# A change to a kernel

A Trainium2 kernel in raw Bass. Each change is traced through the code before it is run; then its result is given, and at the end why.

## The inputs

From the reference program:

~~~python
D_MODEL = 1024
BATCH = 1
SEQ = 512
DEPTH = 1
GRID_W = 64
CTX_LEN = 256
D_MIX = D_MODEL
D_FOURIER = D_MIX // 2
FOURIER_GROUPS = 4
FOURIER_GD = D_FOURIER // FOURIER_GROUPS
D_RG = D_MIX - D_FOURIER
RG_HEADS = 8
RG_HD = D_RG // RG_HEADS
D_IN = D_FOURIER + 2 * D_RG
CONV_W = 4
CONV_PAD_LO = 2
CONV_PAD_HI = CONV_W - 1 - CONV_PAD_LO
RG_C = 8.0
N_EXPERTS = 32
TOP_K = 4
D_FF = D_MODEL
SWIGLU_LIMIT = 7.0
SWIGLU_ALPHA = 1.702
MOE_BLOCK = 256
N_MOD = 6
EPS = 1e-6
kernel_name = 'hybrid_fourier_rglru_moe_dit'
_drawn_inputs = setup_inputs
def setup_inputs(seed: int = 0) -> dict:
    key = jax.random.key(seed)
    ks = jax.random.split(key, 32)
    def nrm(k, shape, scale):
        return jax.random.normal(k, shape, jnp.float32) * scale
    u = jax.random.uniform(ks[14], (DEPTH, 2, D_RG), jnp.float32, 0.9, 0.999)
    a0 = u ** (1.0 / RG_C)
    rg_lam = jnp.log(a0) - jnp.log1p(-a0)
    return {
        'x': nrm(ks[0], (BATCH, SEQ, D_MODEL), 1.0),
        'c': nrm(ks[1], (BATCH, D_MODEL), 1.0),
        'ctx': nrm(ks[2], (BATCH, CTX_LEN, D_MODEL), 1.0),
        'c_ctx': nrm(ks[3], (D_MODEL,), 1.0),
        'w_mod': nrm(ks[4], (DEPTH, D_MODEL, N_MOD * D_MODEL), 0.5 * D_MODEL ** -0.5),
        'b_mod': nrm(ks[5], (DEPTH, N_MOD * D_MODEL), 0.02),
        'g_norm_mix': 1.0 + nrm(ks[6], (DEPTH, D_MODEL), 0.02),
        'g_norm_ffn': 1.0 + nrm(ks[7], (DEPTH, D_MODEL), 0.02),
        'w_in': nrm(ks[8], (DEPTH, D_MODEL, D_IN), D_MODEL ** -0.5),
        'w_fourier': nrm(ks[9], (DEPTH, FOURIER_GROUPS, FOURIER_GD, FOURIER_GD), FOURIER_GD ** -0.5),
        'conv_w': nrm(ks[10], (DEPTH, CONV_W, D_RG), CONV_W ** -0.5),
        'conv_b': nrm(ks[11], (DEPTH, D_RG), 0.02),
        'rg_w_a': nrm(ks[12], (DEPTH, 2, RG_HEADS, RG_HD, RG_HD), RG_HD ** -0.5),
        'rg_b_a': nrm(ks[13], (DEPTH, 2, D_RG), 0.02),
        'rg_w_x': nrm(ks[15], (DEPTH, 2, RG_HEADS, RG_HD, RG_HD), RG_HD ** -0.5),
        'rg_b_x': nrm(ks[16], (DEPTH, 2, D_RG), 0.02),
        'rg_lam': rg_lam,
        'g_out_fourier': 1.0 + nrm(ks[17], (DEPTH, D_FOURIER), 0.02),
        'g_out_rg': 1.0 + nrm(ks[18], (DEPTH, D_RG), 0.02),
        'w_out': nrm(ks[19], (DEPTH, D_MIX, D_MODEL), D_MIX ** -0.5),
        'w_router': nrm(ks[20], (DEPTH, D_MODEL, N_EXPERTS), D_MODEL ** -0.5),
        'b_router': nrm(ks[21], (DEPTH, N_EXPERTS), 0.01),
        'w_gate_up': nrm(ks[22], (DEPTH, N_EXPERTS, D_MODEL, 2 * D_FF), D_MODEL ** -0.5),
        'b_gate_up': nrm(ks[23], (DEPTH, N_EXPERTS, 2 * D_FF), 0.01),
        'w_down': nrm(ks[24], (DEPTH, N_EXPERTS, D_FF, D_MODEL), D_FF ** -0.5),
        'b_down': nrm(ks[25], (DEPTH, N_EXPERTS, D_MODEL), 0.01),
        'g_final': 1.0 + nrm(ks[26], (D_MODEL,), 0.02),
    }
def setup_inputs(seed=0):
    import zlib
    import numpy as np
    out = dict(_drawn_inputs(seed))
    spreads = {}
    factors = {'g_norm_mix': 5.076,
     'g_norm_ffn': 3.339,
     'rg_b_a': 8.0,
     'rg_b_x': 8.0,
     'g_out_fourier': 6.766,
     'g_out_rg': 7.54,
     'b_router': 21.202,
     'b_gate_up': 22.649,
     'b_down': 64.0,
     'g_final': 7.827}
    for name, (base, spread) in spreads.items():
        noise = np.random.default_rng([zlib.crc32(name.encode()), seed]).standard_normal(out[name].shape)
        drawn = base * np.exp(spread * noise) if base else spread * noise
        out[name] = jnp.asarray(drawn.astype(out[name].dtype))
    for name, factor in factors.items():
        out[name] = (out[name] * factor).astype(out[name].dtype)
    return out
~~~

## The kernel

This version passes the check below. Parts that the changes do not touch are left out, as marked.

~~~python
import numpy as np
import concourse.bass as bass
from concourse import mybir
from contextlib import ExitStack
F32 = mybir.dt.float32
F32R = mybir.dt.float32r
BF16 = mybir.dt.bfloat16
I32 = mybir.dt.int32
U32 = mybir.dt.uint32
ALU = mybir.AluOpType
ACT = mybir.ActivationFunctionType
AX = mybir.AxisListType
P = 128
D = 1024
KD = D // P
NL, NC = 512, 256
TL, TC = NL // P, NC // P
DF = 512
DR = 512
GT = DF // P
RT = DR // P
GRID_W = 64
TAPS, PAD_LO = 4, 2
NE, TOPK = 32, 4
FF = 1024
CH = 512
EPS = 1e-6
LIMIT, ALPHA = 7.0, 1.702
RG_C = 8.0
CG = 2
M = P // CG
HF = FF // 2
GW = HF // CG
YW = D // CG
NS = (NL * TOPK - 1) // M
NI = NE + NS
CK = 2
NCH = 12
NGU = 8
NW = 4
NR = 16
OUT_OF_RANGE = 4096
KB = 1024
COLS = {}
_at = 0
for _name, _n in (("c", KD), ("c_ctx", KD), ("g_mix", KD), ("b_shift", KD), ("b_scale", KD),
                  ("conv_w", TAPS * RT), ("conv_b", RT), ("b_a", 2 * RT), ("b_x", 2 * RT),
                  ("lam", 2 * RT), ("g_f", GT), ("g_r", RT)):
    COLS[_name] = (_at, _at + _n)
    _at += _n
NCOL = _at
CST = {}
# ... lines 53 to 57 left out
NCST = _at
def serpentine_order():
    t = np.arange(NL).reshape(NL // GRID_W, GRID_W)
    t[1::2] = t[1::2, ::-1]
    return t.reshape(-1)
def constants():
    p = np.arange(P)
    c = np.zeros((P, NCST), np.float32)
    def put(name, a):
        c[:, CST[name][0]:CST[name][1]] = a
    put("ident", np.eye(P))
    ang = 2 * np.pi * ((p[:, None] * p[None]) % P) / P
    put("cd", np.cos(ang) / np.sqrt(P))
    put("neg_sd", -np.sin(ang) / np.sqrt(P))
    put("ones", 1.0)
    put("slot", p[None] % M)
    put("before", (p[:, None] < p[None]).astype(np.float32))
    put("expert", np.arange(NE)[None])
    put("expert_of_row", np.where((p // NE % CG)[:, None] == np.arange(CG), (p % NE)[:, None], -1))
    put("part", (p // M)[:, None])
    put("index", p[:, None])
    put("eps", EPS)
    put("single", np.arange(NE)[None] + 0.513)
    put("edge", np.array([-1, *range(M, NL, M)])[None])
    put("token", np.stack([np.tile(p[:, None], (1, TL)), np.tile(P * np.arange(TL) - OUT_OF_RANGE, (P, 1))], 2).reshape(P, 2 * TL))
    n = serpentine_order()
    half = n[0:NL // 2]
    ang = 2 * np.pi * ((half[:, None] * n[None]) % NL) / NL
    dft = np.stack([np.cos(ang), np.sin(ang)])
    dft[1, 0] = 1 - 2 * (n % 2)
    return c, (dft / np.sqrt(NL)).astype(np.float32)
def build(nc, x, ctx, w_mod, b_mod, w_in, w_fourier, rg_w_a, rg_w_x, w_out, w_router, b_router,
          wgu, bias_rows, wd, g_norm_ffn, g_final, cols, cst, dft, out):
    h_dram = nc.dram_tensor("h_rows", (NL, D), F32, kind="Internal").ap()
    y_dram = nc.dram_tensor("out_parts", (NL * CG, YW), F32, kind="Internal").ap()
    with ExitStack() as stack:
        base = 16512
        RING = base
        SLOT = [RING + 16 * KB * i for i in range(6)]
        ZA = RING + 96 * KB
        ZB = ZA + 24 * KB
        ZD = ZB + 22 * KB
        ZX = ZD + 32 * KB
        SM = ZX + 16 * KB
        SBUF_END = 229344
        def at(name, shape, off, dt=F32):
            return nc.alloc_sbuf_tensor_at(name, shape, dt, offset=off)
        small_at = [SM]
        def small(name, shape, dt=F32):
            n = int(np.prod(shape[1:])) * mybir.dt.size(dt)
            t = at(name, shape, small_at[0], dt)
            small_at[0] += -(-n // 32) * 32
            assert small_at[0] <= SBUF_END, name
            return t
        ps = stack.enter_context(nc.psum_tensor("ps", [P, 8, 512], F32))
        def sem(name):
            return stack.enter_context(nc.semaphore(name))
        wm_first = [at("wm_0", [P, 2, 2 * D], ZD), at("wm_1", [P, 2, 2 * D], ZD + 16 * KB),
                    at("wm_2", [P, 2, 2 * D], SLOT[3]), at("wm_3", [P, 2, 2 * D], SLOT[4])]
        wm_rest = [at("wm_a", [P, KD, CH], ZD), at("wm_b", [P, KD, CH], ZD + 16 * KB)]
        x_in = at("x_in", [P, TL, D], ZX)
        c_in = at("c_in", [P, TC, D], ZB)
        xs_c = at("xs_c", [P, TC, D], ZB + 8 * KB)
        junk = at("junk", [P, D], ZB + 16 * KB)
        wf = at("wf", [P, GT, P], ZB + 20 * KB)
        xs_l = at("xs_l", [P, TL, D], SLOT[5])
        win = [at(f"win_{i}", [P, KD, CH], SLOT[(4, 1, 2)[i]]) for i in range(3)]
        hT_l = at("hT_l", [P, KD, NL], ZA)
        hT_c = at("hT_c", [P, KD, NC], ZA + 16 * KB)
        hT_l_hi = at("hT_l_hi", [P, KD, NL], SLOT[0], F32R)
        hT_l_lo = at("hT_l_lo", [P, KD, NL], ZA, F32R)
        hT_c_hi = at("hT_c_hi", [P, KD, NC], SLOT[5], F32R)
        hT_c_lo = at("hT_c_lo", [P, KD, NC], ZA + 16 * KB, F32R)
        win_hi = [at(f"win_hi_{i}", [P, KD, P], SLOT[3] + 4 * KB * i, F32R) for i in range(4)]
        win_lo = [at(f"win_lo_{i}", [P, KD, CH], SLOT[(4, 1, 2)[i]], F32R) for i in range(3)]
        gnf = at("gnf", [P, D], SLOT[5] + 12 * KB)
        bc = at("bc", [P, 4, D], ZX)
        mod_rows = at("mod_rows", [2, 2 * D], ZB)
        fold = [at("f_even", [P, GT, NL // 2], SLOT[5]), at("f_odd", [P, GT, NL // 2], SLOT[5] + 4 * KB)]
        upper = at("f_upper", [P, GT, NL // 2], SLOT[5] + 8 * KB)
        dft_sb = at("dft_sb", [P, 2, TL // 2, NL], SLOT[4])
        Y = at("Y", [P, 2, TL // 2, DF], ZA)
        catF = at("catF", [P, GT, NL], SLOT[5])
        NX = PAD_LO + NC + 1 + PAD_LO + NL + 1
        LAT0 = NC + 3
        xp = [at(f"xp_{i}", [P, NX], ZB + 3200 * i) for i in range(2)]
        cv = at("cv", [P, NX - 3], ZB + 6400)
        NB = NC + NL
        xc = at("xc", [P, RT, NB], ZB + 9600)
        gelu = at("gelu", [P, RT, NL], ZA + 16 * KB)
        Am = at("Am", [P, 2, RT, NB], SLOT[0])
        Um = at("Um", [P, 2, RT, NB], SLOT[1] + 8 * KB)
        Rm = at("Rm", [P, RT, NB], SLOT[3])
        Qm = [at(f"Qm_{i}", [P, NB], ZB + 3200 * i) for i in range(2)]
        sqF = at("sqF", [P, GT, NL], ZB + 9600)
        wo = [at("wo_f", [P, GT, D], ZD), at("wo_r", [P, RT, D], ZD + 16 * KB)]
        wo_r_hi = at("wo_r_hi", [P, 2, RT, CH], SLOT[0], F32R)
        wo_r_lo = at("wo_r_lo", [P, RT, D], ZD + 16 * KB, F32R)
        catR = [at("catR_hi", [P, RT, NL], ZA + 16 * KB, F32R), at("catR_lo", [P, 2, RT, NB], SLOT[1] + 8 * KB, F32R)]
        xl = at("xl", [P, TL, D], ZA)
        Fb = at("Fb", [P, TL, D], SLOT[4])
        h_sb = at("h_sb", [P, TL, D], SLOT[4])
        hT2 = [at(f"hT2_{i}", [P, KD, P], SLOT[5] + 4 * KB * i) for i in range(2)]
        junk2 = at("junk2", [P, D], SLOT[5] + 8 * KB)
        RA = ZX
        lg = at("lg", [P, TL, NE], RA)
        ex = at("ex", [P, TL, NE], RA + 512)
        msk = at("msk", [P, TL, NE], RA + 1536)
        gts = at("gts", [P, TL, NE], RA + 2048)
        gtr = at("gtr", [P, TL, NE], RA + 2560)
        mskb = at("mskb", [P, TL, NE], RA + 3072, BF16)
        gtb = at("gtb", [P, TL, NE], RA + 3328, BF16)
        m8 = at("m8", [P, TL, 8], RA + 3584)
        i8 = at("i8", [P, TL, 8], RA + 3712, U32)
        if8 = at("if8", [P, TL, 8], RA + 3840)
        rs8 = at("rs8", [P, 8], RA + 4480)
        chosen = at("chosen", [P, TL, NE, TOPK], RA + 9 * KB)
        lgT = at("lgT", [NE, NL], RA + 5 * KB)
        tokb = at("tokb", [P, 2 * TL], RA + 4 * KB, BF16)
        blocks = at("blocks", [NE, 1], RA + 4640)
        ends = at("ends", [NE, 1], RA + 4672)
        many, n_many, n_single, at_many, at_single, own = [at(n, [NE, NE], RA + 10 * KB + 128 * i)
            for i, n in enumerate(("many", "n_many", "n_single", "at_many", "at_single", "own"))]
        edges = at("edges", [NE, NL // M], RA + 11 * KB)
        keys = at("keys", [NE, NE], RA + 4704)
        later = at("later", [NE, NE], RA + 4832)
        place = at("place", [NE, 4], RA + 4960)
        active = at("active", [NE, NI], RA + 7 * KB)
        table = at("table", [NE, 3 * NI + 2 * NE + 1], RA + 8 * KB)
        ring = at("ring", [P, NR, CK, 2, HF], SLOT[0])
        window = [at(f"window_{i}", [P, CK, 2, HF], w) for i, w in enumerate((ZD, ZD + 8 * KB, ZD + 16 * KB, ZD + 24 * KB))]
        xg = at("xg", [P, D], ZB + 16 * KB)
        bias_raw = at("bias_raw", [P, 3 * CH], ZB + 14 * KB)
        bias_w = at("bias_w", [P, 3 * CH], ZB + 8 * KB, F32R)
        gfin = at("gfin", [P, D], ZX + 8 * KB)
        osb = at("osb", [P, YW], ZB + 20 * KB)
        gb = at("gb", [P, GW], ZX)
        ub = at("ub", [P, GW], ZX + 1 * KB)
        sg = at("sg", [P, GW], ZX + 2 * KB)
        ab = at("ab", [P, GW], ZX + 3 * KB)
        aT = at("aT", [P, 2, GW // P, P], ZX + 4 * KB)
        xT = at("xT", [P, KD, M], ZB + 14 * KB)
        y_sb = at("y_sb", [P, TL, D], SLOT[0])
        o_sb = at("o_sb", [P, TL, D], SLOT[2])
        junk3 = at("junk3", [P, D], SLOT[3])
        wbd_at = small_at[0]
        wbd = small("wbd", [P, 2, 2 * RT, P])
        csb = small("csb", [P, NCST])
        pc = small("pc", [P, NCOL])
        MM = at("MM", [P, GT, 2, P], SLOT[5] + 12 * KB)
        csil = small("csil", [P, KD, 2])
        sh = small("sh", [P, KD, 2])
        sc = small("sc", [P, KD, 2])
        ss = small("ss", [P, 6])
        nsp = small("nsp", [P, 3, 2 * RT])
        sp_t = small("sp_t", [P, 6, 2 * RT])
        rsf = small("rsf", [P, 4, TL])
        wr = small("wr", [P, KD, NE])
        br = small("br", [P, NE])
        beforeb = small("beforeb", [P, P], BF16)
        onesb = small("onesb", [P, P], BF16)
        small_at[0], keep = wbd_at, small_at[0]
        posm = small("posm", [P, TL, NE])
        meta = small("meta", [P, TL, NE, 5], BF16)
        item_e = small("item_e", [P, NI + 2])
        item_o = small("item_o", [P, NI + 2])
        item_i = small("item_i", [P, NI + 2], I32)
        item_p = small("item_p", [P, NI + 1], I32)
        order_i = small("order_i", [P, NE], I32)
        before_i = small("before_i", [P, NE], I32)
        n_items = small("n_items", [P, 1], I32)
        sel = small("sel", [P, TL, P], BF16)
        metab = small("metab", [P, TL, 5], BF16)
        pick = small("pick", [P, P], F32R)
        msb = small("msb", [P, 5])
        idx_n = small("idx_n", [P, 1], I32)
        idx_h = small("idx_h", [P, 1], I32)
        idx_c = small("idx_c", [P, 1], I32)
        table_kept = small("table_kept", [P, 1])
        gate_n = small("gate_n", [P, 1])
        gate_h = small("gate_h", [P, 1])
        assert small_at[0] <= wbd_at + 8 * KB
        small_at[0] = keep
        def col(name):
            a, b = COLS[name]
            return pc[:, a:b]
        def const(name):
            a, b = CST[name]
            return csb[:, a:b]
# ... lines 247 to 254 left out
        names = """ld_cols ld_cst ld_wf ld_ctx ld_x ld_wm0 ld_wm1 ld_wm2 ld_wm3 ld_win0 ld_win1 ld_win2 ld_wbd
            ld_zm0 ld_zm1 ld_bc ld_gnf ld_wo0 ld_wo1 ld_wr ld_bias dve_step act_step
            bias_hi csil_ready mod_done mod_copied mod_turned zeroed t_done t_by_act t_by_dve
            root_in film_ready bf_ready ssq_in xs_ready hl_by_act hl_by_dve
            hc_hi hc_t hc_lo hl_t win_hi_ready win_lo_ready mm_done mm_copied xr_done xr_copied conv_done
            gr_done gelu_done f_done f_upper f_copied gate_mm sig_done z_ready z_done bc_ready y_done y_copied
            dft_done sqF_ready cf_copied ssf_done sp_ready ix_ready a_ready th_ready q_ready w_ready root_ready
            rg_ready sqr_ready ssr_done root_heads rsf_ready catR_hi_ready catR_lo_ready
            wo_hi_ready wo_lo_ready pf_done pf_copied pr_done pr_read x2_ready ssq_ffn rt_ffn lg_copied
            h_ready h_stored blocks_ready begin_done ended_ready items_done ht_done ht_copied lg_done
            tok_picked tok_done m8_ready ex_ready mask_ready pos_done table_ready xg_zero bias_ready
            gate_free lg_turned dve_u slot_used moved_a moved_b meta_done at_done xt_done
            bias_used held g_ready act_ready sel_ready idx_ready cur_ready pick_ready s_sig aT_ready
            xT_ready o_copied gathered scattered ssq_out
            rt_out out_ready stored"""
        S = {n: sem(n) for n in names.split()}
        w_ld = [sem(f"w_loaded_{c}") for c in range(NCH)]
        def load_chunk(sp, c, e, p):
            s = bass.ds((p * NCH + c) & (NR - 1), 1)
            src = wgu[e, c, :, :] if c < NGU else wd[e, c - NGU, :, :]
            sp.dma_start(ring[:, s, :, :, :].rearrange("p s k g n -> p (s k g n)"), src).then_inc(w_ld[c], 16)
        def ring_chunk(c, p):
            return ring[:, bass.ds((p * NCH + c) & (NR - 1), 1), :, :, :].rearrange("p s k g n -> p (s k) g n")
        WBD_ZERO, BC_ZERO, EDGES_ZERO = 1, 2, 3
        ROW_SUMS = (0, 1, 4, 5, 6, 7)
        CHUNKS_A, CHUNKS_B = (0, 1, 2, 3, 4, 5, 8, 9), (6, 7, 10, 11)
        def wait_moved(eng, c, item):
            if c in CHUNKS_A:
                eng.wait_ge(S["moved_a"], len(CHUNKS_A) * item + CHUNKS_A.index(c) + 1)
            else:
                eng.wait_ge(S["moved_b"], len(CHUNKS_B) * item + CHUNKS_B.index(c) + 1)
        def pair(i):
            return ps[:, 2 * i:2 * i + 2, :].rearrange("p b n -> p (b n)")
        TC_U, TU = KD // 2, KD // 2 + KD
        def T_unit(u):
            if u < TC_U:
                return hT_c[:, 2 * u:2 * u + 2, :].rearrange("p k n -> p (k n)")
            return hT_l[:, u - TC_U, :]
        def lg_bank(t):
            return 2 if t == TL - 1 else 0
        def fourier_pair(t):
            return pair((2, 3, 1, 2)[t])
        def win_tile(j):
            i = (1, 2, 0)[j // 4]
            cols_j = slice((j % 4) * P, (j % 4 + 1) * P)
            return win[i][:, :, cols_j], win_hi[j % 4], win_lo[i][:, :, cols_j]
        block = stack.enter_context(nc.Block())
        @block.sync
        def _(sp):
            def load(dst, src, name, n=16):
                sp.dma_start(dst, src).then_inc(S[name], 16)
            load(pc[:, :], cols, "ld_cols")
            load(csb[:, :], cst, "ld_cst")
            load(c_in[:, :, :], rows(ctx), "ld_ctx")
            load(x_in[:, :, :], rows(x), "ld_x")
            for i in range(4):
                load(wm_first[i][:, :, :], wm_v[:, 2 * i:2 * i + 2, 0:2 * D], f"ld_wm{i}")
            load(win[1][:, :, :], win_v[:, :, CH:2 * CH], "ld_win1")
            load(wf[:, :, :], w_fourier.rearrange("g i j -> i g j"), "ld_wf")
            sp.wait_ge(S["zeroed"], BC_ZERO)
            load(bc[0:1, :, :].rearrange("p a d -> p (a d)"), b_mod[2 * D:6 * D].partition_broadcast(1), "ld_bc")
            for i in range(8):
                if i < 2:
                    sp.wait_ge(S["mod_done"], i + 1)
                else:
                    sp.wait_ge(S["z_ready"], i - 1)
                load(wm_rest[i % 2][:, :, :], wm_v[:, :, (4 + i) * CH:(5 + i) * CH], f"ld_zm{i % 2}")
                if i == 1:
                    load(win[2][:, :, :], win_v[:, :, 2 * CH:3 * CH], "ld_win2")
                    sp.wait_ge(S["zeroed"], WBD_ZERO)
                    for a, w in enumerate((rg_w_a, rg_w_x)):
                        v = w.rearrange("d (t s) i j -> s i (d t) j", s=2)
                        for h in range(2):
                            load(wbd[64 * h:64 * h + 64, a, :, 64 * h:64 * h + 64], v[h], "ld_wbd")
                if i == 2:
                    sp.wait_ge(S["mod_done"], 4)
                    load(win[0][:, :, :], win_v[:, :, 0:CH], "ld_win0")
                    load(wr[:, :, :], w_router.rearrange("(k p) e -> p k e", p=P), "ld_wr")
                    load(br[0:NE, 0:1], b_router.rearrange("(e o) -> e o", o=1), "ld_wr")
            sp.wait_ge(S["z_ready"], 7)
            load(wo[0][:, :, :], wo_v[:, 0:4, :], "ld_wo0")
            sp.wait_ge(S["f_done"], GT)
            load(dft_sb[:, 0, :, :], dft[0].rearrange("(m p) n -> p m n", p=P), "ld_wf")
            load(dft_sb[:, 1, :, :], dft[1].rearrange("(m p) n -> p m n", p=P), "ld_wf")
            sp.wait_ge(S["y_done"], 4)
            load(gnf[:, :], g_norm_ffn.partition_broadcast(P), "ld_gnf")
            sp.wait_ge(S["z_ready"], 8)
            load(wo[1][:, :, :], wo_v[:, 4:8, :], "ld_wo1")
            sp.wait_ge(S["dft_done"], GT)
            load(xl[:, :, :], rows(x), "ld_x")
            sp.wait_ge(S["ssf_done"], 1)
            load(bias_raw[:, :], bias_rows, "ld_bias")
            def store_h(t):
                sp.wait_ge(S["h_ready"], t + 1)
                sp.dma_start(h_dram[t * P:(t + 1) * P, :], h_sb[:, t, :]).then_inc(S["h_stored"], 16)
            sp.wait_ge(S["pf_done"], TL)
            load_chunk(sp, 6, 0, 0)
            load_chunk(sp, 7, 0, 0)
            store_h(0)
            store_h(1)
            sp.wait_ge(S["pr_done"], TL)
            for c in range(4):
                load_chunk(sp, c, 0, 0)
            store_h(2)
            store_h(3)
            load_chunk(sp, 4, 0, 0)
            load_chunk(sp, 5, 0, 0)
            sp.wait_ge(S["lg_done"], TL)
            load_chunk(sp, 10, 0, 0)
            load_chunk(sp, 11, 0, 0)
            sp.wait_ge(S["h_stored"], 16 * TL)
            sp.wait_ge(S["gathered"], 16)
            load_chunk(sp, 8, 0, 0)
            load_chunk(sp, 9, 0, 0)
            sp.wait_ge(S["table_ready"], 1)
            n = sp.value_load(n_items[0:1, 0:1], min_val=NE, max_val=NI)
            def last_item_ahead_of(i):
                return sp.value_load(before_i[0:1, bass.ds(i, 1)], min_val=0, max_val=NI)
            def load_expert(i, ahead, ahead_of_last):
                e = sp.value_load(order_i[0:1, bass.ds(i, 1)], min_val=0, max_val=NE - 1)
                for c in range(NCH):
                    if c >= NR - NCH:
                        wait_moved(sp, c - (NR - NCH), ahead)
                    elif ahead_of_last is not None:
                        wait_moved(sp, c + 2 * NCH - NR, ahead_of_last)
                    sp.nop(nofuse=True)
                    sp.wait_ge(w_ld[c], 16 * i)
                    sp.nop(nofuse=True)
                    load_chunk(sp, c, e, i)
            sp.wait_ge(S["scattered"], 16)
            load_expert(1, last_item_ahead_of(1), None)
            with sp.Fori(2, NE) as i:
                last = last_item_ahead_of(i - 1)
                load_expert(i, last_item_ahead_of(i), last)
            load(gfin[:, :], g_final.partition_broadcast(P), "ld_gnf")
            sp.wait_ge(S["gathered"], 16 * (n + 1))
            sp.wait_ge(S["scattered"], 16 * (n + 2))
            for t in range(TL):
                sp.dma_start(y_sb[:, t, :], y_dram.rearrange("(n j) d -> n (j d)", j=CG)[t * P:(t + 1) * P, :]).then_inc(S[f"ld_wm{t}"], 16)
            for t in range(TL):
                sp.wait_ge(S["out_ready"], t + 1)
                sp.dma_start(out[t * P:(t + 1) * P, :], o_sb[:, t, :]).then_inc(S["stored"], 16)
            sp.wait_ge(S["stored"], 16 * TL)
        @block.gpsimd
        def _(pool):
            nc.gpsimd.memset(wbd[:, :, :, :], 0.0).then_inc(S["zeroed"], 1)
            pool.wait_ge(S["ld_cst"], 16)
            nc.gpsimd.tensor_copy(beforeb[:, :], const("before"))
            nc.gpsimd.tensor_copy(onesb[:, :], ones).then_inc(S["bf_ready"], 1)
            pool.wait_ge(S["xs_ready"], TC + TL)
            nc.gpsimd.memset(bc[:, :, :], 0.0).then_inc(S["zeroed"], 1)
            def win_part(j):
                pool.wait_ge(S["win_hi_ready"], j + 1)
                raw, hi, lo = win_tile(j)
                nc.gpsimd.tensor_tensor(lo, raw, hi[:, :, :].bitcast(F32), ALU.subtract).then_inc(S["win_lo_ready"], 1)
            for j in range(4):
                win_part(j)
            pool.wait_ge(S["film_ready"], 1)
            for i in range(2):
                nc.gpsimd.memset(xp[i][:, 0:PAD_LO], 0.0)
                nc.gpsimd.memset(xp[i][:, PAD_LO + NC:PAD_LO + NC + 3], 0.0)
                last = nc.gpsimd.memset(xp[i][:, NX - 1:NX], 0.0)
            last.then_inc(S["zeroed"], 1)
            for k in range(KD):
                pool.wait_ge(S["hc_hi"], k + 1)
                nc.gpsimd.tensor_scalar(hT_c[:, k, :], hT_c[:, k, :], sc[:, k, 1:2], sh[:, k, 1:2], ALU.mult, ALU.add).then_inc(S["hc_t"], 1)
            for k in range(KD):
                pool.wait_ge(S["hc_t"], k + 1)
                last = nc.gpsimd.tensor_tensor(hT_c_lo[:, k, :], hT_c[:, k, :], hT_c_hi[:, k, :].bitcast(F32), ALU.subtract)
            last.then_inc(S["hc_lo"], 1)
            for j in range(4, 12):
                win_part(j)
            for n in range(2 * RT):
                d, t = n // RT, n % RT
                pool.wait_ge(S["a_ready"], n + 1)
                if n == 0:
                    pool.wait_ge(S["conv_done"], RT)
                if n >= 2:
                    pool.wait_ge(S["w_ready"], n - 1)
                nc.gpsimd.tensor_tensor(Qm[n % 2][:, :], Am[:, d, t, :], Am[:, d, t, :], ALU.mult).then_inc(S["q_ready"], 1)
            def wo_part(n):
                pool.wait_ge(S["wo_hi_ready"], n + 1)
                nc.gpsimd.tensor_tensor(wo_r_lo[:, :, n * CH:(n + 1) * CH], wo[1][:, :, n * CH:(n + 1) * CH],
                                        wo_r_hi[:, n, :, :].bitcast(F32), ALU.subtract).then_inc(S["wo_lo_ready"], 1)
# ... lines 439 to 450 left out
            def gather():
                pool.indirect_dma_start(xg[0:M, :], None, h_dram, bass.IndirectOffsetOnAxis(ap=idx_n[0:M, 0:1], axis=0),
                                        bounds_check=last_row, oob_is_err=False).then_inc(S["gathered"], 16)
# ... lines 454 to 473 left out
                        pool.nop(nofuse=True)
                        gather()
                    with pool.If(b == n):
                        scatter(b)
        @block.scalar
        def _(act):
            A = nc.scalar.activation
            def copy_sums(j0, j1):
                for j in range(j0, j1):
                    i = ROW_SUMS[j]
                    act.wait_ge(S["z_done"], j + 1)
                    A(bc[:, i // 2, (i % 2) * CH:(i % 2 + 1) * CH], ps[:, 2 + i % 2, :], ACT.Copy).then_inc(S["bc_ready"], 1)
            def root_heads(i):
                act.wait_ge(S[("ssf_done", "ssr_done")[i]], 1)
                A(rsf[:, 2 + i, :], ps[:, 0, TL * i:TL * (i + 1)], ACT.Sqrt, bias=const("eps"), scale=1.0 / DF).then_inc(S["root_heads"], 1)
            def copy_fourier(t):
                act.wait_ge(S["pf_done"], t + 1)
                A(Fb[:, t, :], fourier_pair(t), ACT.Copy, scale=rsf[:, 0, t:t + 1]).then_inc(S["pf_copied"], 1)
            act.wait_ge(S["ld_cols"], 16)
            a0 = COLS["c"][0]
            A(sp_t[:, 0:2, :].rearrange("p a b -> p (a b)"), pc[:, a0:a0 + 2 * KD], ACT.Sigmoid).then_inc(S["act_step"], 1)
            def norm(t0, t1, src, name):
                act.wait_ge(S[name], 16)
                for t in range(t0, t1):
                    if t:
                        act.wait_ge(S["ssq_in"], t)
                    A(junk[:, :], src[:, t - t0, :], ACT.Square, accum_out=ss[:, t:t + 1]).then_inc(S["ssq_in"], 1)
                act.wait_ge(S["ssq_in"], t1)
                A(ss[:, t0:t1], ss[:, t0:t1], ACT.Sqrt, bias=const("eps"), scale=1.0 / D).then_inc(S["root_in"], 1)
            act.wait_ge(S["ld_cst"], 16)
            norm(0, TC, c_in, "ld_ctx")
            norm(TC, TC + TL, x_in, "ld_x")
            def evac_T(u):
                act.wait_ge(S["t_done"], u + 1)
                A(T_unit(u), ps[:, u % 4, :], ACT.Copy).then_inc(S["t_by_act"], 1)
            for u in range(0, TU, 2):
                evac_T(u)
            def win_part(j):
                if j % 4 == 0:
                    act.wait_ge(S[f"ld_win{(1, 2, 0)[j // 4]}"], 16)
                if j == 0:
                    act.wait_ge(S["mod_done"], 3)
                if j >= 4:
                    act.wait_ge(S[("xr_done", "gr_done")[j // 4 - 1]], j % 4 + 1)
                raw, hi, lo = win_tile(j)
                A(hi[:, :, :], raw, ACT.Copy).then_inc(S["win_hi_ready"], 1)
            for j in range(4):
                win_part(j)
            act.wait_ge(S["film_ready"], 1)
            act.wait_ge(S["t_by_dve"], TU // 2)
            act.wait_ge(S["t_by_act"], TU // 2)
            for k in range(KD):
                A(hT_l_hi[:, k, :], hT_l[:, k, :], ACT.Identity, bias=sh[:, k, 0:1], scale=sc[:, k, 0:1]).then_inc(S["hl_by_act"], 1)
            for k in range(KD):
                A(hT_c_hi[:, k, :], hT_c[:, k, :], ACT.Identity, bias=sh[:, k, 1:2], scale=sc[:, k, 1:2]).then_inc(S["hc_hi"], 1)
            act.wait_ge(S["zeroed"], EDGES_ZERO)
            for t in range(RT):
                act.wait_ge(S["xr_done"], t + 1)
                if t >= 2:
                    act.wait_ge(S["conv_done"], t - 1)
                A(xp[t % 2][:, PAD_LO:PAD_LO + NC], ps[:, t % 2, 0:NC], ACT.Copy)
                A(xp[t % 2][:, NC + 5:NC + 5 + NL], ps[:, 2 + t % 2, :], ACT.Copy).then_inc(S["xr_copied"], 1)
                win_part(4 + t)
            for t in range(RT):
                act.wait_ge(S["gr_done"], t + 1)
                win_part(8 + t)
                A(gelu[:, t, :], ps[:, 4 + t, :], ACT.Gelu_apprx_tanh).then_inc(S["gelu_done"], 1)
            act.wait_ge(S["sp_ready"], 1)
            A(sp_t[:, 2, :], sp_t[:, 1, :], ACT.Exp, scale=-1.0).then_inc(S["sp_ready"], 1)
            for g in range(GT):
                act.wait_ge(S["f_done"], g + 1)
                A(upper[:, g, :], ps[:, 4 + g, NL // 2:], ACT.Copy).then_inc(S["f_upper"], 1)
            for d in range(2):
                for t in range(RT):
                    n = 2 * (RT * d + t)
                    act.wait_ge(S["gate_mm"], n + 1)
                    if d == 1 and t == 0:
                        act.wait_ge(S["root_ready"], RT)
                        act.wait_ge(S["ix_ready"], 2 * RT)
                    A(Rm[:, t, :], pair(n % 2)[:, NC:NC + NB], ACT.Sigmoid,
                      bias=pc[:, COLS["b_a"][0] + RT * d + t:COLS["b_a"][0] + RT * d + t + 1]).then_inc(S["sig_done"], 1)
                    act.wait_ge(S["gate_mm"], n + 2)
                    A(Um[:, d, t, :], pair((n + 1) % 2)[:, NC:NC + NB], ACT.Sigmoid,
                      bias=pc[:, COLS["b_x"][0] + RT * d + t:COLS["b_x"][0] + RT * d + t + 1]).then_inc(S["sig_done"], 1)
                if d == 0:
                    act.wait_ge(S["sp_ready"], 3)
                for t in range(RT):
                    m = RT * d + t
                    act.wait_ge(S["sig_done"], 2 * m + 1)
                    A(Am[:, d, t, :], Rm[:, t, :], ACT.Exp, scale=nsp[:, 0, m:m + 1]).then_inc(S["a_ready"], 1)
                for t in range(RT):
                    m = RT * d + t
                    act.wait_ge(S["a_ready"], m + 1)
                    A(Rm[:, t, :], Rm[:, t, :], ACT.Tanh, scale=nsp[:, 1, m:m + 1]).then_inc(S["th_ready"], 1)
                if d == 1:
                    act.wait_ge(S["ix_ready"], 3 * RT)
                    for g in range(GT):
                        act.wait_ge(S["dft_done"], g + 1)
                        A(sqF[:, g, :], ps[:, 4 + g, :], ACT.Square).then_inc(S["sqF_ready"], 1)
                    for g in range(GT):
                        A(catF[:, g, :], ps[:, 4 + g, :], ACT.Copy, scale=pc[:, COLS["g_f"][0] + g:COLS["g_f"][0] + g + 1]).then_inc(S["cf_copied"], 1)
                    copy_sums(0, 2)
                for t in range(RT):
                    m = RT * d + t
                    act.wait_ge(S["w_ready"], m + 1)
                    A(Rm[:, t, :], Rm[:, t, :], ACT.Sqrt).then_inc(S["root_ready"], 1)
            root_heads(0)
            copy_sums(2, len(ROW_SUMS))
            act.wait_ge(S["rsf_ready"], 1)
            copy_fourier(0)
            copy_fourier(1)
            for t in range(RT):
                act.wait_ge(S["rg_ready"], t + 1)
                A(Um[:, 1, t, NC:], Um[:, 0, t, NC:], ACT.Square).then_inc(S["sqr_ready"], 1)
                A(catR[0][:, t, :], Um[:, 0, t, NC:], ACT.Copy, scale=pc[:, COLS["g_r"][0] + t:COLS["g_r"][0] + t + 1]).then_inc(S["catR_hi_ready"], 1)
            copy_fourier(2)
            copy_fourier(3)
            act.wait_ge(S["ld_bias"], 16)
            A(bias_w[:, :], bias_raw[:, :], ACT.Copy).then_inc(S["bias_hi"], 1)
            root_heads(1)
            act.wait_ge(S["rsf_ready"], 2)
            def square_x2(t):
                act.wait_ge(S["x2_ready"], t + 1)
                if t:
                    act.wait_ge(S["ssq_ffn"], t)
                A(junk2[:, :], xl[:, t, :], ACT.Square, accum_out=ss[:, t:t + 1]).then_inc(S["ssq_ffn"], 1)
            def root_x2(t):
                act.wait_ge(S["ssq_ffn"], t + 1)
                A(rsf[:, 3, t:t + 1], ss[:, t:t + 1], ACT.Sqrt, bias=const("eps"), scale=1.0 / D).then_inc(S["rt_ffn"], 1)
            def copy_hT2(t):
                act.wait_ge(S["ht_done"], 2 * t + 2)
                if t >= 2:
                    act.wait_ge(S["lg_done"], t - 1)
                A(hT2[t % 2][:, :, :].rearrange("p k n -> p (k n)"), pair(2 + t % 2), ACT.Copy).then_inc(S["ht_copied"], 1)
            for t in range(TL - 1):
                square_x2(t)
                root_x2(t)
            copy_hT2(0)
            act.wait_ge(S["ht_done"], 4)
            A(sh[:, :, 0], ps[:, 1, 256:256 + KD], ACT.Copy)
            copy_hT2(1)
            square_x2(3)
            root_x2(3)
            copy_hT2(2)
            copy_hT2(3)
            act.wait_ge(S["m8_ready"], 1)
            for t in range(TL):
                last = A(ex[:, t, :], lg[:, t, :], ACT.Exp, bias=rs8[:, t:t + 1])
            last.then_inc(S["ex_ready"], 1)
            for c in range(NW):
                act.wait_ge(w_ld[c], 16)
                A(window[c][:, :, :, :], ring_chunk(c, 0), ACT.Copy).then_inc(S["moved_a"], 1)
            def copy_aT(h, b):
                act.wait_ge(S["at_done"], 2 * b + 1 + h)
                A(aT[:, h, :, :].rearrange("p i n -> p (i n)"), ps[:, 3, h * GW:(h + 1) * GW], ACT.Copy).then_inc(S["aT_ready"], 1)
            def sigmoid(h, b):
                act.wait_ge(S["g_ready"], 2 * b + 1 + h)
                A(sg[:, :], gb[:, :], ACT.Sigmoid, scale=ALPHA).then_inc(S["s_sig"], 1)
            def move(c, p, b):
                act.wait_ge(w_ld[c], 16 * p + 16)
                act.wait_ge(S["slot_used"], NCH * b + c - NW + 1)
                act.nop(nofuse=True)
                A(window[c % NW][:, :, :, :], ring_chunk(c, p), ACT.Copy).then_inc(S["moved_b"], 1)
            act.wait_ge(S["table_ready"], 1)
            n = act.value_load(n_items[0:1, 0:1], min_val=NE, max_val=NI)
            with act.Fori(0, NI) as b:
                with act.If(b < n):
                    p = act.value_load(item_p[0:1, bass.ds(b, 1)], min_val=0, max_val=NE - 1)
                    A(table_kept[:, :], ones[:, 0:1], ACT.Sigmoid)
                    sigmoid(0, b)
                    move(6, p, b)
                    move(7, p, b)
                    copy_aT(0, b)
                    sigmoid(1, b)
                    move(10, p, b)
                    copy_aT(1, b)
                    move(11, p, b)
            def square_out(t):
                act.wait_ge(S[f"ld_wm{t}"], 32)
                if t:
                    act.wait_ge(S["ssq_out"], t)
                A(junk3[:, :], y_sb[:, t, :], ACT.Square, accum_out=ss[:, t:t + 1]).then_inc(S["ssq_out"], 1)
            def root_out(t):
                act.wait_ge(S["ssq_out"], t + 1)
                A(rsf[:, 1, t:t + 1], ss[:, t:t + 1], ACT.Sqrt, bias=const("eps"), scale=1.0 / D).then_inc(S["rt_out"], 1)
            for t in range(TL):
                square_out(t)
                root_out(t)
        @block.vector
        def _(dve):
            V = nc.vector
            steps = [0]
            def link(ins):
                steps[0] += 1
                ins.then_inc(S["dve_step"], 1)
                dve.wait_ge(S["dve_step"], steps[0])
# ... lines 670 to 676 left out
            def norm(t0, t1, i, src, dst):
                dve.wait_ge(S["root_in"], i + 1)
                link(V.reciprocal(ss[:, t0:t1], ss[:, t0:t1]))
                for t in range(t0, t1):
                    V.tensor_scalar(dst[:, t - t0, :], src[:, t - t0, :], ss[:, t:t + 1], None, ALU.mult).then_inc(S["xs_ready"], 1)
            def evac_T(u):
                dve.wait_ge(S["t_done"], u + 1)
                V.tensor_copy(T_unit(u), ps[:, u % 4, :]).then_inc(S["t_by_dve"], 1)
# ... lines 685 to 707 left out
            for s in range(2):
                last = V.tensor_copy(MM[:, :, s, :], ps[:, 6 + s, :].rearrange("p (g j) -> p g j", g=GT))
            last.then_inc(S["mm_copied"], 1)
            def z_chunk(i):
# ... lines 712 to 714 left out
                W, Z = wm_rest[i % 2], bc[:, i // 2, (i % 2) * CH:(i % 2 + 1) * CH]
# ... lines 716 to 722 left out
            for t in range(RT):
# ... lines 724 to 727 left out
                X = xp[t % 2]
# ... lines 729 to 747 left out
            link(V.scalar_tensor_tensor(q_, q_, 2.0, s_, ALU.mult, ALU.add))
            V.tensor_scalar(nsp[:, 0, :], q_, -RG_C, None, ALU.mult)
            V.tensor_scalar(nsp[:, 1, :], q_, RG_C, None, ALU.mult).then_inc(S["sp_ready"], 1)
            z_chunk(RT + 2)
            def f_fold(g0, g1):
# ... lines 753 to 764 left out
            def y_copy(i):
                dve.wait_ge(S["y_done"], i + 1)
                last = V.tensor_copy(Y[:, i // 2, i % 2, :], ps[:, 4 + i, :])
                if i == 2:
                    link(last)
                    last = V.tensor_copy(Y[0:1, 1, 0, :], ps[0:1, 2, :])
                last.then_inc(S["y_copied"], 1)
            def ix(d):
                for t in range(RT):
                    dve.wait_ge(S["sig_done"], 2 * (RT * d + t) + 2)
                    V.tensor_tensor(Um[:, d, t, :], Um[:, d, t, :], xc[:, t, :], ALU.mult).then_inc(S["ix_ready"], 1)
            def weigh(d):
                for t in range(RT):
                    m = RT * d + t
                    dve.wait_ge(S["q_ready"], m + 1)
                    dve.wait_ge(S["th_ready"], m + 1)
                    V.scalar_tensor_tensor(Rm[:, t, :], Qm[m % 2][:, :], 1.0, Rm[:, t, :], ALU.add, ALU.mult).then_inc(S["w_ready"], 1)
            def drive(d):
                for t in range(RT):
                    m = RT * d + t
                    dve.wait_ge(S["root_ready"], m + 1)
                    V.tensor_tensor(Um[:, d, t, :], Um[:, d, t, :], Rm[:, t, :], ALU.mult).then_inc(S["ix_ready"], 1)
            def scan(d):
                for t in range(RT):
                    a, u = Am[:, d, t, :], Um[:, d, t, :]
                    if t == 0:
                        dve.wait_ge(S["ix_ready"], 2 * RT * (d + 1))
                        if d == 1:
                            dve.wait_ge(S["a_ready"], 2 * RT)
                    if d == 0:
                        link(V.tensor_tensor_scan(u[:, 0:NC], a[:, 0:NC], u[:, 0:NC], 0.0, ALU.mult, ALU.add))
# ... lines 796 to 815 left out
            def rstd_heads(i):
                dve.wait_ge(S["root_heads"], i + 1)
                V.reciprocal(rsf[:, i, :], rsf[:, 2 + i, :]).then_inc(S["rsf_ready"], 1)
# ... lines 819 to 830 left out
            def gated_fourier(t):
                dve.wait_ge(S["pf_copied"], t + 1)
                link(V.tensor_tensor(Fb[:, t, :], Fb[:, t, :], bc[:, 0, :], ALU.mult))
                link(V.tensor_tensor(xl[:, t, :], xl[:, t, :], Fb[:, t, :], ALU.add))
            def residual(t):
                dve.wait_ge(S["pr_done"], t + 1)
                V.scalar_tensor_tensor(Fb[:, t, :], pair(1 + t % 3), rsf[:, 1, t:t + 1], bc[:, 0, :], ALU.mult, ALU.mult).then_inc(S["pr_read"], 1)
                dve.wait_ge(S["pr_read"], t + 1)
                V.tensor_tensor(xl[:, t, :], xl[:, t, :], Fb[:, t, :], ALU.add).then_inc(S["x2_ready"], 1)
            def ffn_norm(t):
                dve.wait_ge(S["rt_ffn"], t + 1)
                link(V.reciprocal(rsf[:, 3, t:t + 1], rsf[:, 3, t:t + 1]))
                V.scalar_tensor_tensor(h_sb[:, t, :], xl[:, t, :], rsf[:, 3, t:t + 1], bc[:, 2, :], ALU.mult, ALU.mult).then_inc(S["h_ready"], 1)
            def move(c, p):
                dve.wait_ge(w_ld[c], 16 * p + 16)
                V.tensor_copy(window[c % NW][:, :, :, :], ring_chunk(c, p)).then_inc(S["moved_a"], 1)
# ... lines 847 to 861 left out
            def pick_slots(b, e):
                return V.scalar_tensor_tensor(sel[:, :, :], const("slot").unsqueeze(1).to_broadcast([P, TL, P]),
                                              item_o[:, bass.ds(b, 1)], posm[:, :, bass.ds(e, 1)].to_broadcast([P, TL, P]),
                                              ALU.add, ALU.is_equal)
            def pick_meta(e):
                return V.tensor_copy(metab[:, :, :], meta[:, :, bass.ds(e, 1), :].rearrange("p t e s -> p t (e s)"))
            def pick_tokens(b, e):
                pick_meta(e)
                pick_slots(b, e).then_inc(S["sel_ready"], 1)
            def pick_expert(b):
                V.tensor_scalar(pick[:, :].rearrange("p (j m) -> p j m", j=CG), const("expert_of_row").unsqueeze(2).to_broadcast([P, CG, M]),
                                item_e[:, bass.ds(b, 1)], None, ALU.is_equal).then_inc(S["pick_ready"], 1)
            def gates_of_rows(v):
                dve.wait_ge(S["meta_done"], v)
                V.tensor_copy(msb[:, :], ps[:, 7, 0:5]).then_inc(S["gate_free"], 1)
                dve.wait_ge(S["gate_free"], v)
                V.tensor_reduce(gate_n[:, :], msb[:, 2:5], AX.X, ALU.add)
            def hold_numbers(v):
                V.scalar_tensor_tensor(idx_h[:, :], idx_n[:, :], float(CG), const("part"), ALU.mult, ALU.add)
                V.tensor_copy(gate_h[:, :], gate_n[:, :]).then_inc(S["held"], 1)
                dve.wait_ge(S["held"], v)
            def numbers(v):
                gates_of_rows(v)
                V.scalar_tensor_tensor(idx_n[:, :], msb[:, 0:1], float(OUT_OF_RANGE), msb[:, 1:2], ALU.add, ALU.add).then_inc(S["idx_ready"], 1)
            def logits(t0, t1):
                V.tensor_scalar(lgT[:, t0 * P:t1 * P], ps[0:NE, lg_bank(t0), t0 * P:t1 * P], br[0:NE, 1:2], None, ALU.add).then_inc(S["lg_copied"], 1)
# ... lines 888 to 915 left out
            def gates():
                dve.wait_ge(S["ex_ready"], 1)
                link(V.tensor_tensor(ex[:, :, :], ex[:, :, :], msk[:, :, :], ALU.mult))
                link(V.tensor_reduce(rs8[:, 4:4 + TL], ex[:, :, :], AX.X, ALU.add))
                link(V.reciprocal(rs8[:, 4:4 + TL], rs8[:, 4:4 + TL]))
                link(V.tensor_tensor(gts[:, :, :], ex[:, :, :], rs8[:, 4:4 + TL].unsqueeze(2).to_broadcast([P, TL, NE]), ALU.mult))
            def split_gates():
                link(V.tensor_copy(meta[:, :, :, 2], gts[:, :, :]))
                link(V.tensor_tensor(gtr[:, :, :], gts[:, :, :], meta[:, :, :, 2], ALU.subtract))
                link(V.tensor_copy(meta[:, :, :, 3], gtr[:, :, :]))
                link(V.tensor_tensor(gts[:, :, :], gtr[:, :, :], meta[:, :, :, 3], ALU.subtract))
                link(V.tensor_copy(meta[:, :, :, 4], gts[:, :, :]))
# ... lines 928 to 986 left out
            def shift_rows(v):
                dve.wait_ge(S["xt_done"], v)
                V.tensor_tensor(xT[:, :, :], ps[:, 4, :].rearrange("p (k m) -> p k m", k=KD), shift_col.to_broadcast([P, KD, M]), ALU.add
                                ).then_inc(S["xT_ready"], 1)
# ... lines 991 to 1011 left out
                    def second(c):
                        dve.wait_ge(S["slot_used"], NCH * b + c - NW + 1)
                        move(c, p)
                    def first_of_next(c):
                        dve.wait_ge(S["slot_used"], NCH * b + NCH + c - NW + 1)
                        move(c, p_next)
# ... lines 1018 to 1040 left out
            def scaled(t):
                dve.wait_ge(S["rt_out"], t + 1)
                link(V.reciprocal(rsf[:, 1, t:t + 1], rsf[:, 1, t:t + 1]))
                V.scalar_tensor_tensor(o_sb[:, t, :], y_sb[:, t, :], rsf[:, 1, t:t + 1], gfin[:, :], ALU.mult, ALU.mult).then_inc(S["out_ready"], 1)
# ... lines 1045 to 1047 left out
        def _(pe):
            MMUL = nc.tensor.matmul
# ... lines 1050 to 1065 left out
            def mod_rows_of(i):
                pe.wait_ge(S[f"ld_wm{i}"], 16)
                for k in (2 * i, 2 * i + 1):
                    for q in range(4):
                        last = MMUL(ps[32 * q:32 * q + 2, 6, :], csil[:, k, :], wm_first[i][:, k % 2, q * CH:(q + 1) * CH],
                                    start=(k == 0), stop=(k == KD - 1))
                last.then_inc(S["mod_done"], 1)
# ... lines 1073 to 1094 left out
            def latents(j, bank, waits=False):
                return project(j, bank, hT_l_hi, hT_l_lo, NL, waits)
            def context(j, bank):
                return project(j, bank, hT_c_hi, hT_c_lo, NC)
# ... lines 1099 to 1107 left out
            for t in range(RT):
                latents(4 + t, 4 + t).then_inc(S["gr_done"], 1)
            for g in range(GT):
                pe.wait_ge(S["gelu_done"], g + 1)
                latents(8 + g, 4 + g).then_inc(S["f_done"], 1)
# ... lines 1113 to 1127 left out
            def z_sum(j, i):
                if j >= 2:
                    pe.wait_ge(S["bc_ready"], j - 1)
                pe.wait_ge(S["z_ready"], i + 1)
                MMUL(ps[:, 2 + i % 2, :], ones, bc[:, i // 2, (i % 2) * CH:(i % 2 + 1) * CH], start=True, stop=True).then_inc(S["z_done"], 1)
# ... lines 1133 to 1135 left out
            for s in range(2):
                for m in range(TL // 2):
                    for g in range(GT):
                        last = MMUL(ps[:, 4 + 2 * s + m, g * P:(g + 1) * P], fold[s][:, g, m * P:(m + 1) * P], MM[:, g, s, :],
                                    start=True, stop=True)
# ... lines 1141 to 1144 left out
            pe.wait_ge(S["ld_wf"], 48)
            for g in range(GT):
                for s in range(2):
                    for m in range(TL // 2):
# ... lines 1149 to 1154 left out
            def sum_rows(j0, j1):
                for j in range(j0, j1):
                    z_sum(j, ROW_SUMS[j])
            sum_rows(0, 2)
            def square_sums(i, sq, name):
                for t in range(TL):
                    for g in range(GT):
                        last = MMUL(ps[:, 0, TL * i + t:TL * i + t + 1], sq(g, t), ones[:, 0:1], start=(g == 0), stop=(g == GT - 1))
                last.then_inc(S[name], 1)
            def project_fourier(t):
                for n in range(2):
                    for k in range(GT):
                        last = MMUL(fourier_pair(t)[:, n * CH:(n + 1) * CH], catF[:, k, t * P:(t + 1) * P], wo[0][:, k, n * CH:(n + 1) * CH],
                                    start=(k == 0), stop=(k == GT - 1))
                last.then_inc(S["pf_done"], 1)
            def project_recurrent(t):
# ... lines 1171 to 1184 left out
                last.then_inc(S["pr_done"], 1)
            pe.wait_ge(S["sqF_ready"], GT)
            square_sums(0, lambda g, t: sqF[:, g, t * P:(t + 1) * P], "ssf_done")
            pe.wait_ge(S["cf_copied"], GT)
            pe.wait_ge(S["ld_wo0"], 16)
            project_fourier(0)
# ... lines 1191 to 1216 left out
            def route(t):
                pe.wait_ge(S["ht_copied"], t + 1)
                for k in range(KD):
                    last = MMUL(ps[0:NE, lg_bank(t), t * P:(t + 1) * P], wr[:, k, :], hT2[t % 2][:, k, :], start=(k == 0), stop=(k == KD - 1))
                last.then_inc(S["lg_done"], 1)
            def shift_columns():
                pe.wait_ge(S["z_ready"], 4)
                for k in range(KD):
                    MMUL(ps[:, 1, 256 + k:257 + k], bc[:, 1, k * P:(k + 1) * P], ones[:, 0:1], start=True, stop=True)
            def route_shift():
                for k in range(KD):
                    MMUL(ps[0:NE, 0, 3 * P:3 * P + 1], wr[:, k, :], shift_col[:, k, :], start=(k == 0), stop=(k == KD - 1))
            def turn_logits(t0, t1):
                pe.wait_ge(S["lg_copied"], 1 + (t0 == TL - 1))
                for t in range(t0, t1):
                    last = nc.tensor.transpose(ps[:, 1, t * NE:(t + 1) * NE], lgT[:, t * P:(t + 1) * P], ident[0:NE, 0:NE])
                last.then_inc(S["lg_turned"], 1)
# ... lines 1234 to 1256 left out
            def slots_meta(v):
                pe.wait_ge(S["sel_ready"], v)
                for t in range(TL):
                    last = MMUL(ps[:, 7, 0:5], sel[:, t, :], metab[:, t, :], start=(t == 0), stop=(t == TL - 1))
                last.then_inc(S["meta_done"], 1)
# ... lines 1262 to 1267 left out
            def rows_to_channels(v):
                pe.wait_ge(S["gathered"], v)
                pe.nop(nofuse=True)
                for k in range(KD):
                    last = nc.tensor.transpose(ps[:, 4, k * M:(k + 1) * M], xg[0:M, k * P:(k + 1) * P], ident[0:M, 0:M])
                last.then_inc(S["xt_done"], 1)
# ... lines 1274 to 1278 left out
            def bias(bank):
                return MMUL(ps[:, bank, :], pick[:, :], bias_w[:, bank * CH:(bank + 1) * CH], start=True, stop=False)
# ... lines 1281 to 1330 left out
_PERM = serpentine_order()
def expert_biases(b_gate_up, b_down):
    gu = np.asarray(b_gate_up)[0].reshape(NE, 2, 2, CG, GW).transpose(3, 0, 2, 1, 4).reshape(CG, NE, 2 * CH)
    dn = np.asarray(b_down)[0].reshape(NE, CG, YW).transpose(1, 0, 2)
    rows = np.concatenate([gu, dn], axis=2).reshape(CG * NE, 3 * CH)
    return np.ascontiguousarray(np.concatenate([rows, rows]))
def gate_up_chunks(w):
    v = np.asarray(w)[0].reshape(NE, NGU // 2, CK, P, 2, 2, HF)
    return np.ascontiguousarray(v.transpose(0, 5, 1, 3, 2, 4, 6)).reshape(NE, NGU, P, CK * 2 * HF)
def down_chunks(w):
    v = np.asarray(w)[0].reshape(NE, NCH - NGU, CK, P, D)
    return np.ascontiguousarray(v.transpose(0, 1, 3, 2, 4)).reshape(NE, NCH - NGU, P, CK * D)
def kernel(x, c, ctx, c_ctx, w_mod, b_mod, g_norm_mix, g_norm_ffn, w_in, w_fourier, conv_w,
# ... lines 1344 to 1363 left out
    args = [nc.dram_tensor(f"in_{k}", v.shape, mybir.dt.from_np(v.dtype), kind="ExternalInput").ap()
            for k, v in arrays.items()]
    out = nc.dram_tensor("out_rows", (NL, D), F32, kind="ExternalOutput").ap()
# ... lines 1367 to 1372 left out
~~~

## The check

Each version is built for the chip and then run in the instruction-level simulator with its race detector on. The run must end, and the outputs must be finite and agree with the reference within bounds. A version can fail by a data race, a semaphore race, a deadlock, NaN or inf, wrong values, a read of memory that it has not written, or a refusal by the build. The simulator fills memory that was never written with NaN and refuses most reads of bytes that still belong to an earlier tile.

## Change 1, to the kernel above

~~~diff
--- before.py
+++ after.py
@@ -149,7 +149,7 @@
         Um = at("Um", [P, 2, RT, NB], SLOT[1] + 8 * KB)
         Rm = at("Rm", [P, RT, NB], SLOT[3])
         Qm = [at(f"Qm_{i}", [P, NB], ZB + 3200 * i) for i in range(2)]
-        sqF = at("sqF", [P, GT, NL], ZB + 9600)
+        sqF = at("sqF", [P, GT, NL], SLOT[4] + 8 * KB)
         wo = [at("wo_f", [P, GT, D], ZD), at("wo_r", [P, RT, D], ZD + 16 * KB)]
         wo_r_hi = at("wo_r_hi", [P, 2, RT, CH], SLOT[0], F32R)
         wo_r_lo = at("wo_r_lo", [P, RT, D], ZD + 16 * KB, F32R)
@@ -343,6 +343,7 @@
             sp.wait_ge(S["dft_done"], GT)
             load(xl[:, :, :], rows(x), "ld_x")
             sp.wait_ge(S["ssf_done"], 1)
+            sp.wait_ge(S["ix_ready"], 3 * RT)
             load(bias_raw[:, :], bias_rows, "ld_bias")
             def store_h(t):
                 sp.wait_ge(S["h_ready"], t + 1)
@@ -561,18 +562,17 @@
                     m = RT * d + t
                     act.wait_ge(S["sig_done"], 2 * m + 1)
                     A(Am[:, d, t, :], Rm[:, t, :], ACT.Exp, scale=nsp[:, 0, m:m + 1]).then_inc(S["a_ready"], 1)
-                for t in range(RT):
-                    m = RT * d + t
-                    act.wait_ge(S["a_ready"], m + 1)
-                    A(Rm[:, t, :], Rm[:, t, :], ACT.Tanh, scale=nsp[:, 1, m:m + 1]).then_inc(S["th_ready"], 1)
                 if d == 1:
-                    act.wait_ge(S["ix_ready"], 3 * RT)
                     for g in range(GT):
                         act.wait_ge(S["dft_done"], g + 1)
                         A(sqF[:, g, :], ps[:, 4 + g, :], ACT.Square).then_inc(S["sqF_ready"], 1)
                     for g in range(GT):
                         A(catF[:, g, :], ps[:, 4 + g, :], ACT.Copy, scale=pc[:, COLS["g_f"][0] + g:COLS["g_f"][0] + g + 1]).then_inc(S["cf_copied"], 1)
                     copy_sums(0, 2)
+                for t in range(RT):
+                    m = RT * d + t
+                    act.wait_ge(S["a_ready"], m + 1)
+                    A(Rm[:, t, :], Rm[:, t, :], ACT.Tanh, scale=nsp[:, 1, m:m + 1]).then_inc(S["th_ready"], 1)
                 for t in range(RT):
                     m = RT * d + t
                     act.wait_ge(S["w_ready"], m + 1)
~~~

### Trace

1. Hunks in order.
 - `sqF`, 4·512·4 = 8192 bytes per partition, moves from ZB+9600 to SLOT[4]+8 KiB.
 - SP gains `ix_ready >= 12` between the `ssf_done` wait and the load of `bias_raw` (ZB+14 KiB).
 - On ACT with d=1, the `sqF`, `catF` and `copy_sums(0, 2)` work moves ahead of the four Tanh, and ACT's `ix_ready >= 12` goes. For d=0 the order is Exp, Tanh, Sqrt as before.

2. Does the new address cut into live data? SLOT[4] is RING+64 KiB, so `sqF` covers RING+72 to RING+80 KiB and stops where SLOT[5] and `catF` begin. `dft_sb` is 2·2·512·4 = 8192 bytes and covers RING+64 to RING+72. This matters because the first Square's own wait is only for `dft_done >= 1`, while PE may still read `dft_sb` for later g. The ranges touch but do not overlap. `Rm` is 12 KiB from SLOT[3] and ends 4 KiB below SLOT[4]; `Um` ends at SLOT[3].

3. Earlier tenants of those bytes are `wm_3` and `win_0`/`win_lo_0`. PE reads `win_lo_0` in `latents(8 + g, ...)`, which raises `f_done`; SP waits for `f_done >= 4` before loading `dft_sb`, and PE waits for `ld_wf >= 48` before its DFT. Thus `dft_done >= 1` is behind the last `win_lo_0` read. The raw weights are read by ACT's `win_part` and Pool's subtraction, both before that projection. `wm_3` is older still.

4. Later tenants are `Fb` and `h_sb`. `Fb[:, 2]` starts at SLOT[4]+8 KiB and `Fb[:, 3]` at +12 KiB, exactly over `sqF`. PE's last `sqF` read raises `ssf_done`. ACT waits for that in `root_heads(0)` before any `copy_fourier`, so the writes of Fb rows 2 and 3 come after it. DVE writes Fb after `pf_copied` or `pr_done`, later again.

5. What did the removed ACT wait protect? Old `sqF` lay inside `xc` (ZB+9600 to ZB+21888), which `ix(1)` reads. `sqF` has left that area, so only `bias_raw` (ZB+14336 to 20480) and `bias_w` (ZB+8192 to 14336) still replace `xc`. The `ix` and `drive` loops give four increments each; `scan(0)` needs 8 and `scan(1)` needs 16, so 12 stands for the end of `ix(1)`. SP now waits for it directly. ACT writes `bias_w` after `ld_bias`, which inherits that order. PE's gate matmuls that read `xc` precede `ssf_done`.

6. Could `catF` still need the lost wait? It covers SLOT[5] to +8 KiB, over `f_even` and `f_odd`. Those are DVE writes read by PE for Y, before the DFT. All four Squares, including `dft_done >= 4`, precede the first `catF` copy on ACT. This closes without `ix_ready`.

7. PSUM and `bc`: the Squares and copies read banks 4 to 7 after `dft_done`. `copy_sums(0, 2)` reads banks 2 and 3 after `z_done` 1 and 2 and writes `bc[:, 0, 0:1024]`. `z_done` also means PE has read those `bc` halves. `square_sums(0)` may now write bank 0 sooner, but ACT's sigmoids from that pair are ahead of the Squares. `project_fourier(0)` writes banks 4 and 5 only after `cf_copied >= 4`.

8. `Rm` through the move: Exp of d=1 reads it, and Tanh rewrites it after `a_ready >= m + 1`. For m=4 that is 5, for m=7 it is 8. The intervening block touches no `Rm`. DVE's `weigh(1)` waits for `th_ready` 5 to 8, so it starts later with the same values; Sqrt still follows `w_ready`.

9. Is there a cycle? Tanh d=1 now comes after `dft_done >= 4` and `z_done >= 2`. The DFT uses `Y`, copied by DVE's `y_copy`. Should DVE issue a needed `y_copy` after `weigh(1)`, ACT would wait for PE, PE for DVE and DVE for `th_ready`. The DVE main sequence is not printed, so this order cannot be confirmed or used as a finding. The first two sums need only `z_ready` 1 and 2, and the loader reached `z_ready >= 7` before `wo_f`.

10. SP's new wait: `ix(1)` needs `sig_done` up to 16, raised by sigmoids ahead of the moved block. The `xl`, `dft_sb` and weight loads are already issued, so no printed input of `ix(1)` sits behind this wait. Only DVE increments `ix_ready`.

11. No printed line shows a fault. The riskiest new access is the first Square into SLOT[4]+8 KiB during the remaining DFT reads; the exact 8 KiB size of `dft_sb` closes it. The residual risk is a hang from the unprinted position of `y_copy`; the forecast is a pass.

Verdict before the run: it passes the check (chance of passing: 87 in 100).

### Result

The version passed the check.

## Why change 1 passed

A near version failed with a data race:

~~~text
RaceCondition: Single-core race (core 0)
WRITE(bias_raw_143) without proper synchronization with prior op READ(xc_89) which is DVE instruction #194, but this WRITE is only synchronized with DVE instructions through #192. The current op is SDMA packets on HWDGE queue of SP (qSPDynamicHW) engines 0,1,2,3,4,5,6,7,8,9,10,11,12,13,14,15 (#33 on engine 0).
Prior Instruction I-1720 : DVE TensorTensor wait:S[sig_done]>=12 out=[dt.float32@Um_92_set+3840:[[6144, 128], [1, 768]]] in=[dt.float32@Um_92_set+3840:[[6144, 128], [1, 768]], dt.float32@xc_89_set+768:[[3072, 128], [1, 768]]] op=AluOpType.mult  update:S[ix_ready]++1
[cut]
~~~

From that version to this one:

~~~diff
--- before.py
+++ after.py
@@ -344,4 +344,5 @@
             load(xl[:, :, :], rows(x), "ld_x")
             sp.wait_ge(S["ssf_done"], 1)
+            sp.wait_ge(S["ix_ready"], 3 * RT)
             load(bias_raw[:, :], bias_rows, "ld_bias")
             def store_h(t):
~~~

The weak place is the reuse of `xc`. `xc` spans ZB+9600 to ZB+21888, and `bias_raw` spans ZB+14336 to ZB+20480. Before the change, ACT's `act.wait_ge(S["ix_ready"], 3 * RT)` preceded the Squares. `sqF_ready` and PE's `ssf_done` therefore carried the end of `ix(1)` to SP. The change removes that wait from ACT, so `ssf_done` no longer says that DVE has read `xc`. SP's own `sp.wait_ge(S["ix_ready"], 3 * RT)` restores the order directly.

The near version lacks just this line. Its message names the load of `bias_raw` against I-1720. That instruction waits for `sig_done>=12` and reads `xc` at element 768, which makes it `ix(1)` with t=1: 2·(4+1)+2 = 12. Its bytes, ZB+12672 to ZB+15744, share ZB+14336 to ZB+15744 with `bias_raw`.

The deciding rule comes from the message and the code: a write over old bytes must be ordered after every earlier reader. The new `sqF` also fits, because `dft_sb` ends after 8 KiB, where `sqF` starts, and `Fb` rows 2 and 3 come only after `ssf_done`.

On a chip. No chip run of this version is shown, and a pass in the simulator leaves that open.

The trace in hindsight. Step 5 decided it, by following the removed wait to `bias_raw` and `bias_w`.

One claim in step 5 is false: "only `bias_raw` ... and `bias_w` ... still replace `xc`". `xT` (ZB+14336, 2 KiB), `xg` (ZB+16384, 4 KiB) and `osb` (ZB+20480, 2 KiB) overlap it too; they serve the later expert phase.

Step 10's "weight loads are already issued" holds for `wo` but not for the expert chunks: `load_chunk(sp, 6, 0, 0)` follows the new wait. Step 4's "Later tenants are `Fb` and `h_sb`" is incomplete: `ring` slot 9 covers RING+72 to RING+80 KiB, exactly over `sqF`, and `load_chunk(sp, 9, 0, 0)` fills it only after the wait for `h_stored`. None of these errors changes the result.

Step 9 left the place of `y_copy` open on unprinted lines; the pass settles that the simulated run does not hang there. Step 5's order of `ix`, `drive` and the PE gate reads also rests partly on left-out lines.

To carry over. When a buffer move lets a wait be dropped from one engine, list every later write over the old bytes that relied on that wait through a chain of semaphores, and find the wait that now orders each one.
